# A change to a kernel

A Trainium2 kernel in raw Bass. Each change is traced through the code before it is run; then its result is given, and at the end why.

## The inputs

From the reference program:

~~~python
D_MODEL = 1024
BATCH = 1
SEQ = 1024
DEPTH = 1
PLE_DIM = 256
MLA_HEADS = 8
QK_NOPE = 64
QK_ROPE = 32
V_HEAD = 64
Q_LORA = 384
KV_LORA = 256
ROPE_THETA = 10000.0
Q_BLOCK = 128
SSM_WIDTH = 512
SSM_GROUP = 16
SSM_GROUPS = SSM_WIDTH // SSM_GROUP
SSM_STATE = 64
DT_MIN = 1e-3
DT_MAX = 1e-1
D_FF = 2816
LN_EPS = 1e-5
RMS_EPS = 1e-6
ALPHA = (2.0 * DEPTH) ** 0.25
BETA = (8.0 * DEPTH) ** -0.25
MLA_WIDTH = MLA_HEADS * V_HEAD
SPLIT_POINTS = (Q_LORA,
                Q_LORA + KV_LORA,
                Q_LORA + KV_LORA + QK_ROPE,
                Q_LORA + KV_LORA + QK_ROPE + SSM_WIDTH,
                Q_LORA + KV_LORA + QK_ROPE + SSM_WIDTH + D_MODEL)
IN_COLS = Q_LORA + KV_LORA + QK_ROPE + SSM_WIDTH + 2 * D_MODEL
_first_inputs = first_inputs
_narrow_inputs = first_inputs
CTX_LEN = 256
GRID_W = 64
N_MIXERS = 4
BRANCH_W = D_MODEL // 2
MIX_W = N_MIXERS * BRANCH_W
HEAD_DIM = 64
N_HEADS_A = BRANCH_W // HEAD_DIM
A_CONV = 4
RG_C = 8.0
B_CONV = 3
def setup_inputs(seed=0):
    out = dict(first_inputs(seed))
    for name, value in second_inputs(seed + 1).items():
        if name != "x":
            out[name + "_2"] = value
    return out
def setup_inputs(seed=0):
    import zlib
    import numpy as np
    out = dict(_drawn_inputs(seed))
    spreads = {}
    factors = {'ctx_2': 64.0,
     'c_ctx_2': 64.0,
     'mod_b_2': 8.0,
     'norm_g_2': 8.0,
     'a_wr_2': 64.0,
     'a_br_2': 64.0,
     'a_wi_2': 52.696,
     'a_bi_2': 64.0,
     'a_lam_2': 40.088,
     'b_conv_2': 3.737,
     'c_conv_2': 25.252,
     'c_ln_g_2': 200.0,
     'c_ln_b_2': 200.0,
     'c_pw_2': 7.765,
     'c_pw_b_2': 200.0,
     'd_w_2': 4.682,
     'd_b_2': 200.0,
     'd_scale_2': 31.169,
     'a_conv_2': 8.0}
    for name, (base, spread) in spreads.items():
        noise = np.random.default_rng([zlib.crc32(name.encode()), seed]).standard_normal(out[name].shape)
        drawn = base * np.exp(spread * noise) if base else spread * noise
        out[name] = __import__('jax').numpy.asarray(drawn.astype(out[name].dtype))
    for name, factor in factors.items():
        out[name] = (out[name] * factor).astype(out[name].dtype)
    return out
~~~

## The kernel

This version passes the check below. Parts that the changes do not touch are left out, as marked.

~~~python
import itertools
import numpy as np
import concourse.bass as bass
from concourse import mybir
from concourse.alu_op_type import AluOpType as ALU
F32 = mybir.dt.float32
F32R = mybir.dt.float32r
I32 = mybir.dt.int32
ACT = mybir.ActivationFunctionType
AX = mybir.AxisListType
ALPHA = 2.0 ** 0.25
LN_EPS = 1e-5
# ... lines 13 to 76 left out
        self.n, self.at, self.ends, self.slot, self.before = n, 0, {}, {}, {}
# ... lines 78 to 95 left out
        self.places, self.before, self.raws = (), [], []
# ... lines 97 to 136 left out
        f.before = sorted({lying[p] for p in f.places if p in lying})
# ... lines 138 to 182 left out
def build(nc, t, plan):
# ... lines 184 to 411 left out
    def tensor(e):
# ... lines 413 to 769 left out
        def attention():
# ... lines 771 to 780 left out
                    j = 3 * hd + k
                    u = uq[j // 8]
                    e.wait_ge(w_hi(u), w_lo(u))
                    pairs.append((blk(u, 128 * (j % 8)), (CQ[:, 0, k, half(h)], CQ[:, 1, k, half(h)])))
                e.wait_ge(ac("cq", 2), ve("cq", 2), *misc.free(use))
                mms(group3(PS[:, m, :], pairs)).then_inc(*mm.inc(*use))
                if h and hd in (2, 5, 7):
                    release(uq[(2, 5, 7).index(hd)])
            def pair_k(p, h):
                use = ("hk", p, h)
                m = misc.take(use, (ac, "kf", p, h), (ve, "kh", 2 * p, h))
                pairs = [(blk(uk, 128 * (2 * p + k)), (CKV[:, 0, k, half(h)], CKV[:, 1, k, half(h)])) for k in range(2)]
                e.wait_ge(w_hi(uk), w_lo(uk), ac("ckv", 1), ve("ckv", 1), *misc.free(use))
                mms(group3(PS[:, m, :], pairs)).then_inc(*mm.inc(*use))
                if h and p == 3:
                    release(uk)
            def heads_v(b, i):
                use = ("hv", b, i)
                e.wait_ge(w_hi(uv), w_lo(uv), ac("ckv", 1), ve("ckv", 1))
                if b:
                    misc.take(use, (ve, "vh", b, i))
                    e.wait_ge(*misc.free(use))
                else:
                    e.wait_ge(*[sig(*event) for sig, *event in banks.ends[4 + i]])
                for j in range(2):
                    rows = slice(256 * i + 128 * j, 256 * i + 128 * j + 128)
                    pairs = [((CKV[:, 0, k, rows], CKV[:, 1, k, rows]), blk(uv, 512 * k + 256 * b, 256)) for k in range(2)]
                    done = mms(group3(values_bank(b, i)[:, 256 * j:256 * j + 256], pairs))
                done.then_inc(*mm.inc(*use))
                if b and i == 3:
                    release(uv)
            def scores(n):
                hd, i = n // 8, n % 8
                e.wait_ge(ac("qh", hd, 1), ve("qh", hd, 1), ac("kh", hd, 1), ve("kh", hd, 1), ac("kr"), ve("kr"))
                if n < 2:
                    e.wait_ge(ve("yb", 7, 1), ve("vh", 0, n))
                else:
                    e.wait_ge(ac("ex", n - 2))
                for h in range(2):
                    q = (QH[:, hd % 2, 0, 128 * i:128 * i + 128], QH[:, hd % 2, 1, 128 * i:128 * i + 128])
                    k = (KH[:, hd % 2, 0, half(h)], KH[:, hd % 2, 1, half(h)])
                    done = mms(group3(PS[:, 2 + 2 * (n % 2) + h, :], [(q, k)]))
                done.then_inc(*mm.inc("sc", n))
            def turn(n):
                for g in range(2):
                    e.wait_ge(ac("ex", n), dma("const")("cols"))
                    e.wait_ge(ve("pt", n - 1, g) if n else ve("vh", 0, 2 + g))
                    trs([(PS[:, 6 + g, 128 * k:128 * k + 128], PROB[n % 3][:, g, 128 * k:128 * k + 128], ident[:])
                         for k in range(4)]).then_inc(*mm.inc("tr", n, g))
            def values(j):
                hd, p, use = j // 4, j % 2, ("val", j)
                m = misc.take(use, (ve, "ot", j))
                out, items = PS[:, m, 0:256], []
                for n in range(8):
                    v = VH[:, n, hd % 4]
                    both = (out, v.rearrange("p a d -> p (a d)"), PT[:, p, 0, n, :], n == 0, n == 7)
                    rest = (out[0:64], v[:, 0], PT[:, p, 1, n, :], False, False)
                    items += [rest, both] if n == 7 else [both, rest]
                sums = PS[0:64, m, 256:512]
                e.wait_ge(ve("wt", 2 * j + 1), *misc.free(use))
                mms([(sums[:, 128 * q:128 * q + 128], ones[:, 0:64], weight(2 * j + q), True, True) for q in range(2)])
                e.wait_ge(ac("pt", 2 * j + 1, 1), ve("pt", 2 * j + 1, 1), ve("vh", hd // 4, 3))
                mms(items).then_inc(*mm.inc(*use))
            for h in range(2):
                pair_k(0, h)
            for i in (0, 1):
                heads_v(0, i)
            for h in range(2):
                head_q(0, h)
            for i in (2, 3):
                heads_v(0, i)
            for n in range(67):
                hd, i = n // 8, n % 8
                if 2 <= n < 66:
                    turn(n - 2)
                if n < 64:
                    scores(n)
                if n >= 4 and n % 2 == 0:
                    values((n - 4) // 2)
                if hd < 7 and i in (1, 2):
                    head_q(hd + 1, i - 1)
                if hd in (1, 3, 5) and i in (3, 4):
                    pair_k((hd + 1) // 2, i - 3)
                if n in (34, 35):
                    for q in ((0,), (1, 2, 3))[n - 34]:
                        heads_v(1, q)
            mm.same("att_end")
            for b in range(8):
                banks.ends[b] = ((mm, "att_end"), (ac, "att_end"), (ve, "att_end"))
        def attention_rows():
            for j in range(4):
                u = w.take()
                for m in (2 * j, 2 * j + 1):
                    for h in range(2):
                        use = ("ya", m, h)
                        banks.take(use, (ve, "ya0", m, h))
                        product(u, 512 * (m % 2), 4, OTS[:, 0], OTS[:, 1], h, use, ac("ots", 3, h), ve("ots", 3, h))
                release(u)
        def merge():
            nonlocal side
            def out_product(u, m, h):
                use = ("wo", m, h)
                banks.take(use, (ve, *use))
                product8(u, h, use, "mh", pair=mh_pair, beside=h == 1, within=m in (3, 6) and h == 1 or None)
            us = [w.take() for _ in range(8)]
            us += us[3:] + [w.take() for _ in range(3)]
            for i, (u, (m, h)) in enumerate(zip(us, MERGE)):
                if i == 8:
                    side = merge_norm(0)
                out_product(u, m, h)
                if u not in us[i + 1:]:
                    release(u)
            flush()
            side = merge_norm(1)
        def norm_h(h):
            steps = norm("ln4", h)
            for _ in range(3):
                next(steps)
                yield
            square_sum("h", h, 8, lambda k: SQ[k][:])
            yield
        def embed():
            nonlocal side
            first = {name: w.take() for name in EMBED_UNITS}
            again = {name: w.take() for name in EMBED_UNITS[:5]}
            for n, (m, h) in enumerate(EMBED):
                us = first if n < 12 else again
                up_ = us["ab"[m // 4]]
                use, use2 = ("pg", m, h), ("pp", m, h)
                if n == 8:
                    flush()
                    side = norm_h(0)
                banks.take(use, (ac, *use))
                product8(us[m], h, use, "ln3", beside=True, within=n in (1, 2, 3, 8, 9, 10, 12) or None)
                if h == 1 or m < 4:
                    release(us[m])
                banks.take(use2, (ve, *use2))
                e.wait_ge(w_hi(up_), w_lo(up_), ve("pes", 1, h), *banks.free(use2))
                mms(group3(bank(*use2), [(blk(up_, 256 * (m % 4) + 128 * k), pes(k, h)) for k in range(2)])).then_inc(
                    *mm.inc(*use2))
                if n in (3, 11, 15):
                    release(up_)
        def plane(ct, *names):
            us = [w.take() for _ in names]
            for h in range(2):
                for u, (name, sig, end) in zip(us, names):
                    use = (name, ct, h)
                    banks.take(use, (sig, end, ct, h))
                    product8(u, h, use, "h")
                    if h == 1:
                        release(u)
        def gates(n, ct):
            for s in range(2):
                for q in range(2):
                    use = ("gt", ct, n, s, q)
                    banks.take(use, (ac, *use))
                    e.wait_ge(dma("gw")(ct), ve("xc", n, ct), *banks.free(use))
                    mms([(bank(*use), GW[:, 2 * n + q, :], XC[n][:, half(s)], True, True)]).then_inc(*mm.inc(*use))
        def first_planes():
            steps = norm_h(1)
            names = ("va", ac, "va"), ("dv", ac, "dv"), ("cg", ac, "cg"), ("ca", ve, "uu"), ("bc", ac, "bc")
            us = [w.take() for _ in names]
            for h in range(2):
                if h:
                    banks.skip()
                for i, (u, (name, sig, end)) in enumerate(zip(us, names)):
                    use = (name, 0, h)
                    banks.take(use, (sig, end, 0, h))
# ... lines 949 to 1100 left out
    def scalar(e):
# ... lines 1102 to 1460 left out
        def attention():
# ... lines 1462 to 1467 left out
                    e.wait_ge(ac("qh", hd - 1, h), ve("qh", hd - 1, h))
                else:
                    e.wait_ge(ve("kr0", 1))
                x = HELD[:, h, :]
                act(x[0:64], PS[0:64, misc.slot.get(("hq", hd, h), 0), :], ACT.Copy).then_inc(*ac.inc("qa", hd, h))
                e.wait_ge(ve("qb", hd, h), ac("qa", hd, h))
                if hd > 1:
                    e.wait_ge(mm("sc", 8 * hd - 9))
                act(QH[:, hd % 2, 0, half(h)], x, ACT.Copy).then_inc(*ac.inc("qh", hd, h))
                if h and hd in (2, 5, 7):
                    release(uq[(2, 5, 7).index(hd)])
            def k_out(hd, h):
                dst, p = KH[0:64, hd % 2, 0, half(h)], hd // 2
                if hd > 1:
                    e.wait_ge(mm("sc", 8 * hd - 9))
                if hd % 2:
                    e.wait_ge(ac("kf", p, h))
                    act(dst, KF[:, half(h)], ACT.Copy).then_inc(*ac.inc("kh", hd, h))
                    return
                ps = PS[:, misc.slot.get(("hk", p, h), 0), :]
                e.wait_ge(mm("hk", p, h))
                act(dst, ps[0:64], ACT.Copy).then_inc(*ac.inc("kh", hd, h))
                e.wait_ge(ve("kh", hd - 1, h) if hd else mm("yb", 7, 1))
                act(KF[:, half(h)], ps[64:128], ACT.Copy).then_inc(*ac.inc("kf", p, h))
                if h and hd == 6:
                    release(uk)
            def v_out(b, i):
                e.wait_ge(mm("hv", b, i), mm("val", 15) if b else mm("yb", 7, 1))
                act(VH[:, 2 * i:2 * i + 2, :, 0, :], values_bank(b, i).rearrange(
                    "p (n h d) -> p n h d", n=2, h=4), ACT.Copy).then_inc(*ac.inc("vh", b, i))
                if b and i == 3:
                    release(uv)
            def o_out(j):
                hd, qb = j // 4, j % 4
                e.wait_ge(mm("val", j))
                if hd in (4, 6):
                    e.wait_ge(dma(f"spill_o{hd // 2 - 2}")("o"))
                act(OT[64 * (hd % 2):64 * (hd % 2) + 64, (hd // 2) % 2, 256 * qb:256 * qb + 256],
                    PS[0:64, misc.slot.get(("val", j), 0), 0:256], ACT.Copy).then_inc(*ac.inc("oc", j))
            def o_split(m, hs=(0, 1)):
                for h in hs:
                    e.wait_ge(ve("ot", 8 * m + 5 + 2 * h), mm("hq", 7, 1), mm("hv", 1, 3))
                    if m < 2:
                        e.wait_ge(dma("ob")("ob"))
                    else:
                        e.wait_ge(ac("ots", 1, 1), ve("ots", 1, 1))
                    act(OTS[:, 0, m, half(h)], heads_out(m)[:, half(h)], ACT.Copy).then_inc(*ac.inc("ots", m, h))
            def turn_out(n):
                p, j, o = (n // 2) % 2, n // 2, 128 * (n % 2)
                for g in range(2):
                    e.wait_ge(mm("tr", n, g))
                    if j > 1:
                        e.wait_ge(mm("val", j - 2))
                    else:
                        e.wait_ge(ac("cq", 2), ve("cq", 2), ve("kr", 1, 1))
                    act(PT[:, p, 0, 4 * g:4 * g + 4, o:o + 128], PS[:, 6 + g, :].rearrange("p (k q) -> p k q", q=128),
                        ACT.Copy).then_inc(*ac.inc("pt", n, g))
            def exps(n):
                _, nb, sm, _ = stat(n)
                e.wait_ge(ve("nb", n))
                if n > 2:
                    e.wait_ge(mm("tr", n - 3, 1))
                elif n < 2:
                    e.wait_ge(*[stored("yb", m, h) for m in range(8) for h in range(2)])
                else:
                    e.wait_ge(mm("yb", 7, 1))
                d.activation(PROB[n % 3], PS[:, 2 + 2 * (n % 2):4 + 2 * (n % 2), :], ACT.Exp, bias=nb, scale=SCALE,
                             accum_out=sm).then_inc(*ac.inc("ex", n))
            for h in range(2):
                e.wait_ge(ve("hst"), ve("yb", 7, 1))
                k_out(0, h)
            for h in range(2):
                for q in range(2):
                    e.wait_ge(ve("kr0", h))
                    act(KH[64:128, q, 0, half(h)], LR[0][64:128, half(h)], ACT.Copy).then_inc(*ac.inc("kr", h, q))
            ac.same("kr")
            for i in (0, 1):
                v_out(0, i)
            for h in range(2):
                q_out(0, h)
# ... lines 1548 to 1558 stand in the diff
                    o_split((n - 58) // 2)
                if n and hd < 7:
                    if i in (1, 2):
                        q_out(hd + 1, i - 1)
                    if i in (3, 4):
                        k_out(hd + 1, i - 3)
                if n in (35, 36):
                    for q in range(2):
                        v_out(1, 2 * (n - 35) + q)
                if n == 65:
                    o_split(3, (0,))
            o_out(31)
            o_split(3, (1,))
            ac.same("att_end")
            for i in range(NTMP):
                tmps.ends[i] = ((ac, "att_end"), (ve, "att_end"))
        def attention_rows():
            for j in range(4):
                u = w.take()
                for m in (2 * j, 2 * j + 1):
                    for h in range(2):
                        use = ("ya", m, h)
                        tmps.take(use, (ve, "xs", "mh", m, h), (ac, "xs", "mh", m, h))
                        e.wait_ge(ve("y", m, h))
                        act(MH[:, m, half(h)], tmp(*use), ACT.Copy).then_inc(*ac.inc("xs", "mh", m, h))
                release(u)
        def merge():
            nonlocal side
            us = [w.take() for _ in range(8)]
            us += us[3:] + [w.take() for _ in range(3)]
            for u in us[:3]:
                release(u)
            side = norm("ln2", 0, mm("ya", 7, 1))
            for i, u in enumerate(us[8:]):
                if i in (0, 1, 3, 4, 5):
                    hook()
                release(u)
            flush()
            side = norm("ln2", 1, mm("ya", 7, 1))
        def h_part(k, h):
            use = ("hp", h, k)
            tmps.take(use, (ve, "xs", "h", k, h))
            e.wait_ge(ve("hy", k, h))
            act(XS[:, 0, k, half(h)], tmp(*use), ACT.Identity, bias=SHIFT[:, k, 0:1]).then_inc(*ac.inc("xs", "h", k, h))
        def h_squares(h):
            for k in range(8):
                e.wait_ge(ve("ln4", "y0", k, h), mm("ln4", "var", 7, h))
                act(SQ[k][:], X[:, k, half(h)], ACT.Square, bias=col("ln4_b", k)).then_inc(*ac.inc("sq", "h", h, k))
        def biased(h):
            for k in range(8):
                x = X[:, k, half(h)]
                e.wait_ge(ac("sq", "h", h, k))
                act(x, x, ACT.Identity, bias=col("ln4_b", k)).then_inc(*ac.inc("ln4", "y", k, h))
        def embed():
            nonlocal side
            first = {name: w.take() for name in EMBED_UNITS}
            again = {name: w.take() for name in EMBED_UNITS[:5]}
            halves()
            def scale_x(h):
                for k in range(8):
                    x, j = X[:, k, half(h)], 8 * LNS.index("ln3") + k
                    e.wait_ge(ac("xs", "ln3", k, h), ve("xs", "ln3", k, h), ve("ab"))
                    act(x, x, ACT.Identity, bias=AB[:, j:j + 1], scale=ALPHA).then_inc(*ac.inc("sx", k, h))
            def gate(n):
                m, h = EMBED[n]
                us, use = first if n < 12 else again, ("pg", m, h)
                tmps.take(use, (ve, "pe", m, h))
                e.wait_ge(mm(*use), *tmps.free(use))
                act(tmp(*use), bank(*use), ACT.Sigmoid).then_inc(*ac.inc(*use))
                if h == 1 or m < 4:
                    w.left.add(us[m])
                if n in (3, 11, 15):
                    w.left.add(us["ab"[m // 4]])
                w.limit = w.taken + 4 if n == 15 else len(forms)
                halves()
            scale_x(0)
            hook()
            gate(0)
            hook()
            gate(1)
# ... lines 1639 to 1892 left out
    def vector(e):
# ... lines 1894 to 2184 left out
        def latents():
# ... lines 2186 to 2189 left out
            def normal(name, i0, n, h):
                scale = tmp("rs", name, h)
                rstd(name, h, scale)
                for k in range(n):
                    x = LAT[:, i0 + k, half(h)]
                    e.wait_ge(ve("rs", name, h))
                    stt(x, x, col(name + "_norm_g", k), scale, ALU.mult, ALU.mult).then_inc(*ve.inc("lat", name, k, h))
# ... lines 2197 to 2203 left out
            normal("kv", 1, 2, 0)
            release(us[0])
            normal("kv", 1, 2, 1)
            pump(40)
            release(us[3])
            normal("q", 3, 3, 0)
            release(us[4])
            release(us[5])
            normal("q", 3, 3, 1)
# ... lines 2213 to 2588 left out
                    scan(y, x, b, 0.0).then_inc(*ve.inc("kscan", n, ct))
                e_ = 255 if n == 0 else 0
                e.wait_ge(ve("kscan", n, 3))
                d.tensor_copy(HST[:, 0:4, n:n + 1], KR[n][:, :, e_:e_ + 1]).then_inc(*ve.inc("hst0", n))
            ve.same("hst")
            ssm_rows(3)
        def attention():
            uq = [w.take(), w.take()]
            uk, uv = w.take(), w.take()
            uq.append(w.take())
            def q_out(hd, h):
                x = HELD[:, h, :]
                e.wait_ge(mm("hq", hd, h), dma("cs")("cs"))
                if hd:
                    e.wait_ge(ac("qh", hd - 1, h), ve("qh", hd - 1, h))
                else:
                    e.wait_ge(ve("kr0", 1))
                tt(x[64:128], PS[64:128, misc.slot.get(("hq", hd, h), 0), :], CS[64:128, half(h)], ALU.mult).then_inc(
                    *ve.inc("qb", hd, h))
                e.wait_ge(ac("qh", hd, h), ve("qb", hd, h))
                low(QH[:, hd % 2, 1, half(h)], x, QH[:, hd % 2, 0, half(h)]).then_inc(*ve.inc("qh", hd, h))
                if h and hd in (2, 5, 7):
                    release(uq[(2, 5, 7).index(hd)])
            def k_out(hd, h):
                src = KF[:, half(h)] if hd % 2 else PS[0:64, misc.slot.get(("hk", hd // 2, h), 0), :]
                e.wait_ge(ac("kh", hd, h))
                low(KH[0:64, hd % 2, 1, half(h)], src, KH[0:64, hd % 2, 0, half(h)]).then_inc(*ve.inc("kh", hd, h))
                if h and hd == 6:
                    release(uk)
            def v_out(b, i):
                e.wait_ge(ac("vh", b, i))
                low(VH[:, 2 * i:2 * i + 2, :, 1, :], values_bank(b, i).rearrange(
                    "p (n h d) -> p n h d", n=2, h=4), VH[:, 2 * i:2 * i + 2, :, 0, :]).then_inc(*ve.inc("vh", b, i))
                if b and i == 3:
                    release(uv)
            def o_out(j):
                hd, qb = j // 4, j % 4
                x = OT[64 * (hd % 2):64 * (hd % 2) + 64, (hd // 2) % 2, 256 * qb:256 * qb + 256]
                e.wait_ge(ac("oc", j))
                ps = PS[:, misc.slot.get(("val", j), 0), :]
                tt(x, x, ps[64:128, 0:256], ALU.add).then_inc(*ve.inc("ot0", j))
                e.wait_ge(ve("ot0", j))
                tt(x, x, ps[0:64, 256:512], ALU.mult).then_inc(*ve.inc("ot", j))
            def row_max(n):
                mx, nb, _, _ = stat(n)
                e.wait_ge(mm("sc", n))
                d.tensor_reduce(mx, PS[:, 2 + 2 * (n % 2):4 + 2 * (n % 2), :], AX.XY, ALU.max).then_inc(*ve.inc("mx", n))
                e.wait_ge(ve("mx", n))
                ts(nb, mx, -SCALE, None, ALU.mult).then_inc(*ve.inc("nb", n))
            def normal(n):
                _, _, sm, ri = stat(n)
                e.wait_ge(ac("ex", n))
                d.reciprocal(ri, sm).then_inc(*ve.inc("ri", n))
                e.wait_ge(ve("ri", n), dma("const")("cols"))
                if n > 3:
                    e.wait_ge(mm("val", n // 2 - 2))
                ts(weight(n), ident[:], ri, None, ALU.mult).then_inc(*ve.inc("wt", n))
            def turn_out(n):
                p, o = (n // 2) % 2, 128 * (n % 2)
                for g in range(2):
                    e.wait_ge(ac("pt", n, g))
                    low(PT[:, p, 1, 4 * g:4 * g + 4, o:o + 128], PS[:, 6 + g, :].rearrange("p (k q) -> p k q", q=128),
                        PT[:, p, 0, 4 * g:4 * g + 4, o:o + 128]).then_inc(*ve.inc("pt", n, g))
            def o_split(m, hs=(0, 1)):
                for h in hs:
                    e.wait_ge(ac("ots", m, h))
                    low(OTS[:, 1, m, half(h)], heads_out(m)[:, half(h)], OTS[:, 0, m, half(h)]).then_inc(*ve.inc("ots", m, h))
            for h in range(2):
                k_out(0, h)
            for h in range(2):
                for q in range(2):
                    e.wait_ge(ac("kr", h, q))
                    low(KH[64:128, q, 1, half(h)], LR[0][64:128, half(h)], KH[64:128, q, 0, half(h)]).then_inc(*ve.inc("kr", h, q))
            ve.same("kr")
            for i in (0, 1):
                v_out(0, i)
            for h in range(2):
                q_out(0, h)
            for i in (2, 3):
                v_out(0, i)
# ... lines 2669 to 2679 stand in the diff
                if n and hd < 7:
                    if i in (1, 2):
                        q_out(hd + 1, i - 1)
                    if i in (3, 4):
                        k_out(hd + 1, i - 3)
                if n in (35, 36):
                    for q in range(2):
                        v_out(1, 2 * (n - 35) + q)
                if n == 66:
                    o_split(3, (0,))
            o_out(31)
            o_split(3, (1,))
            ve.same("att_end")
        def attention_rows():
            for j in range(4):
                u = w.take()
                for m in (2 * j, 2 * j + 1):
                    for h in range(2):
                        x = tmp("ya", m, h)
                        e.wait_ge(mm("ya", m, h), dma(f"ga{m}")("ga"), *tmps.free(("ya", m, h)))
                        tt(x, bank("ya", m, h), GA[:, m, half(h)], ALU.mult).then_inc(*ve.inc("ya0", m, h))
                        e.wait_ge(ve("ya0", m, h), dma(f"gyb{m}")("gyb"))
                        tt(x, x, GYB[:, m, half(h)], ALU.add).then_inc(*ve.inc("y", m, h))
                        e.wait_ge(ac("xs", "mh", m, h))
                        low(ML[:, m, half(h)], x, MH[:, m, half(h)]).then_inc(*ve.inc("xs", "mh", m, h))
                release(u)
        def merge():
            nonlocal side
            def x_now(k, h):
                return ve("wo", k, h)
            def out_product(m, h):
                x = XA[:, m, half(h)]
                e.wait_ge(mm("wo", m, h), dma(f"mx{m // 2}")("x"))
                stt(x, x, ALPHA, bank("wo", m, h), ALU.mult, ALU.add).then_inc(*ve.inc("wo", m, h))
                order = [k for k, g in MERGE if g == h]
                norm_add("ln2", order.index(m), h, XA, x_now, ve("cxy", 7), order)
            us = [w.take() for _ in range(8)]
            us += us[3:] + [w.take() for _ in range(3)]
            for i, (u, (m, h)) in enumerate(zip(us, MERGE)):
                if i == 8:
                    side = norm("ln2", 0, XA, x_now)
                for _ in range((2, 0, 0, 1, 1, 1, 0, 0)[i - 8] if h else 0):
                    hook()
                out_product(m, h)
                if u not in us[i + 1:]:
                    release(u)
            flush()
            side = norm("ln2", 1, XA, x_now)
        def h_rows(h):
            def part(k):
                e.wait_ge(ac("xs", "h", k, h))
                stt(XS[:, 1, k, half(h)], tmp("hp", h, k), SHIFT[:, k, 0:1], XS[:, 0, k, half(h)].bitcast(F32),
                    ALU.add, ALU.subtract).then_inc(*ve.inc("xs", "h", k, h))
            rstd("h", h, HX[:, h, :])
            for k in range(8):
                e.wait_ge(ve("gc", 1), ve("rs", "h", h), ac("ln4", "y", k, h), *tmps.free(("hp", h, k)))
                stt(tmp("hp", h, k), X[:, k, half(h)], GC[:, 0, k:k + 1], HX[:, h, :], ALU.mult, ALU.mult).then_inc(
                    *ve.inc("hy", k, h))
                if k:
                    part(k - 1)
                if k % 4 == 3:
                    yield
            part(7)
            yield
        def embed_rows(h):
            for k in range(2):
                hi, lo = pes(k, h)
                e.wait_ge(ac("pes", k, h))
                low(lo, HSf[:, 2 * k + h, 1, 0:512], hi).then_inc(*ve.inc("pes", k, h))
        def embed():
            nonlocal side
            first = {name: w.take() for name in EMBED_UNITS}
            again = {name: w.take() for name in EMBED_UNITS[:5]}
            def x_now(k, h):
                return ve("pe", k, h)
            def add(n):
                m, h = EMBED[n]
                us, s, x = first if n < 12 else again, tmp("pg", m, h), X[:, m, half(h)]
                e.wait_ge(ac("pg", m, h), mm("pp", m, h))
                tt(s, s, bank("pp", m, h), ALU.mult).then_inc(*ve.inc("pp", m, h))
# ... lines 2760 to 3562 left out
~~~

## The check

Each version is built for the chip and then run in the instruction-level simulator with its race detector on. The run must end, and the outputs must be finite and agree with the reference within bounds. A version can fail by a data race, a semaphore race, a deadlock, NaN or inf, wrong values, a read of memory that it has not written, or a refusal by the build. The simulator fills memory that was never written with NaN and refuses most reads of bytes that still belong to an earlier tile.

## Change 1, to the kernel above

~~~diff
--- before.py
+++ after.py
@@ -1548,11 +1548,13 @@
             for i in (2, 3):
                 v_out(0, i)
             for n in range(67):
+                if n % 2 == 1 and n < 65:
+                    exps(n - 1)
+                if 2 <= n < 66:
+                    turn_out(n - 2)
                 if n >= 5 and n % 2 == 1:
                     o_out((n - 5) // 2)
-                if 2 <= n < 66:
-                    turn_out(n - 2)
-                if 1 <= n < 65:
+                if 1 <= n < 65 and n % 2 == 0:
                     exps(n - 1)
                 hd, i = (n - 1) // 8, (n - 1) % 8
                 if n in (58, 60, 62):
@@ -2669,11 +2671,11 @@
             for n in range(67):
                 if 1 <= n < 65:
                     row_max(n - 1)
+                if 2 <= n < 66:
+                    turn_out(n - 2)
+                    normal(n - 2)
                 if n >= 5 and n % 2 == 1:
                     o_out((n - 5) // 2)
-                if 2 <= n < 66:
-                    normal(n - 2)
-                    turn_out(n - 2)
                 if n in (59, 61, 63):
                     o_split((n - 59) // 2)
                 hd, i = (n - 1) // 8, (n - 1) % 8
~~~

### Trace

1. Diff, in order.
 - Scalar `attention` loop: `exps(n-1)` moves to the front of odd trips (`PROB`, score banks 2-5, `ex`). `turn_out(n-2)` now precedes `o_out((n-5)//2)` (`PT`, banks 6/7, `pt`; then `OT`, misc bank, `oc`). Even trips keep `turn_out`, then `exps`.
 - Vector `attention` loop: `turn_out(n-2)` now precedes `normal(n-2)`, and both precede `o_out` (`pt`, `wt`, `ri`, `ot`). No shape, operand or wait changes.

2. Does moving `exps` earlier lose a wait? It still carries `ve("nb", n)` and `mm("tr", n-3, 1)`. At n=5 `exps(4)` needs `tr(1)`, made at tensor trip 3, and `nb(4)`, which needs `sc(4)` from tensor trip 4. `scores(4)` waits for `ex(2)`, issued on scalar trip 3. All of these lie earlier, so it closes. At n=1 `exps(0)` needs `sc(0)` and the `stored` waits, as before. The last odd trip with it, n=63, gives `exps(62)`; n=64 gives `exps(63)`. No index is lost or doubled: odd and even trips together cover 0 to 63.

3. Does the `normal`/`turn_out` swap starve `values`? `values(j)` waits for `wt(2j+1)` and then `pt(2j+1)`. Vector makes both on trip 2j+3, and the tensor engine wants them on trip 2j+4. `turn_out` does not read `ri` or `wt`, so no data depends on the swap.

4. Does `turn_out` ahead of `o_out` close a cycle? `o_out(j)` runs on trip 2j+5 and ends the misc bank of `values(j)` through `misc.take(use, (ve, "ot", j))`. On that trip Scalar's `turn_out(2j+3)` waits for `mm("tr", 2j+3, g)`, issued by the tensor engine at the start of trip 2j+5. So `ot(j)` now needs every tensor instruction of trip 2j+4 to have got past its waits. The question is whether something late in trip 2j+4 needs `ot(j)`.

5. Misc bank count: scores write banks `2 + 2*(n%2) + h`, that is 2 to 5, and turns write 6 and 7. PSUM has 8 banks per partition, as the Trainium skill's PSUM page states, so banks 0 and 1 remain for misc during this loop.

6. Ordinary trips. Trip 8h+2, for h from 1 to 6, issues `values`, then `head_q(.,1)`, which with alternate banks reuses the bank of `head_q(.,0)`. That one ends at `q_out(.,0)` on consumer trip 8h+2, after `turn_out(8h)`, whose turn is at the start of the same tensor trip. No cycle. On trip 8h+3 `pair_k` reuses the bank of the previous `values`; its `ot` needs the turn of trip 8h+3, which precedes `pair_k`. This closes too.

7. The exceptional trip is n=34, with hd=4 and i=2. The tensor engine issues `turn(32)`, `scores(34)`, `values(15)`, `head_q(5, 1)`, and then, from `if n in (34, 35)`, `heads_v(1, 0)`, which does `misc.take(...)` and `e.wait_ge(*misc.free(use))`. That is three misc uses in one trip with two banks. The third must reuse the bank of `values(15)` or of `head_q(5,1)`.

8. Which bank is it? The slot rule is in left-out lines, but either choice can be followed. If it is that of `values(15)`, it waits for `ot(15)`. If it is that of `head_q(5,1)`, it waits for `q_out(5,1)`, which stands on consumer trip 35 after `turn_out(33)`.

9. `ot(15)`: vector trip 35 runs `row_max(34)`, then `turn_out(33)`, then `normal(33)`, then `o_out(15)`. `turn_out(33)` waits for `ac("pt", 33, 0)`. Scalar trip 35 runs `exps(34)`, which passes, and then `turn_out(33)`, which waits for `mm("tr", 33, 0)`. `turn(33)` is on tensor trip 35, behind `heads_v(1, 0)`. Scalar's `o_out(15)`, which makes `oc(15)`, is also behind its `turn_out(33)`.

10. The ring is therefore: `heads_v(1,0)` → `ot(15)` → vector `turn_out(33)` → `pt(33)` → scalar `turn_out(33)` → `tr(33)` → behind `heads_v(1,0)`. In the old order `o_out(15)` came before `turn_out(33)` on both engines, and `values(15)` needed only `pt(31)` and `wt(31)`, so the bank came free. The step 8 alternative would block as well.

11. Weighing: no earlier trip shows a race or a stale read, since the waits travel with their instructions. The ring at trip 34 does not depend on timing, only on the program order of each queue. The forecast is that the three engines stop there.

Verdict before the run: it deadlocks (chance of passing: 4 in 100).

### Result

The version deadlocked.

~~~text
DeadlockException: Deadlock detected!
simulate(): machine quiescent with 56 timeline(s) still parked — deadlock:
  core 0 I-19542: parked on SemWait { wait: SyncWait { sync_type: semaphore, id: 100, ant_name: Some("matmul_done"), wait_mode: sem_ge_imm, wait_value: Some(696), wait_reg: None }, receive_overhead_ns: 8 }
  core 0 I-26207: parked on SemWait { wait: SyncWait { sync_type: semaphore, id: 101, ant_name: Some("activation_done"), wait_mode: sem_ge_imm, wait_value: Some(585), wait_reg: None }, receive_overhead_ns: 7 }
[cut]
~~~

## Trying a fix

Step 10's ring fits: `matmul_done` 696 is likely Scalar's wait for `tr(33)`, `activation_done` 585 likely Vector's for `pt(33)`; the cut hides the tensor wait. `heads_v(1, 0)` must follow `turn(33)`. Moving it to trip 35 supplies that and keeps every reordered line.

~~~diff
--- before.py
+++ after.py
@@ -862,6 +862,6 @@
                 if hd in (1, 3, 5) and i in (3, 4):
                     pair_k((hd + 1) // 2, i - 3)
-                if n in (34, 35):
-                    for q in ((0,), (1, 2, 3))[n - 34]:
+                if n == 35:
+                    for q in range(4):
                         heads_v(1, q)
             mm.same("att_end")
~~~

`turn(33)` and `scores(35)` now precede all four `heads_v(1, q)`. Their banks come free at `ot(15)`, `q_out(5, 1)`, `vh(1, 0)` and `vh(1, 1)`, all made on consumer trip 35. The misc order is unchanged, and `values(16)` still follows. Ordinary trips with `head_q` or `pair_k` close. The risk is a left-out slot rule, or a race that the deadlock hid; both look small. Chance of passing: 88 in 100.

The patched version passed the check.

The pass bears out the cause: with `heads_v(1, 0)` behind `turn(33)` the ring is gone, and no second fault shows. It was not run on a chip. The patch cures the fault and keeps every reordered line. It gives up only issuing `heads_v(1, 0)` on trip 34, ahead of `turn(33)`. That its bank is freed by `ot(15)`, and who parked on the two named semaphores, rest on left-out lines.

## Why change 1 failed

The deciding rule comes from the code: each queue meets its waits in program order, and a misc bank is taken again only after the end event of its last use. In the passing kernel `o_out(15)` stood before `turn_out(33)` on both engines, so `ot(15)` did not depend on `turn(33)` and the bank came free.

A chip would hang too (not run): the Trainium skill's hang-debugging page lists unsatisfiable semaphore waits as a cause of hangs.

The trace in hindsight. The forecast was right. Steps 7 to 10 decided it. Step 10 says `values(15)` "needed only `pt(31)` and `wt(31)`"; the code also has it wait for `ve("vh", 0, 3)` (`hd` is 3) and `*misc.free(use)`. The ring is unaffected.

Steps 5 to 8 rest on left-out lines for the two-bank misc pool and its slot choice. Step 8 left open which bank is reused. Given two banks, the passing kernel settles it: `q_out(5, 1)` already stood after `turn_out(33)` on vector trip 35 there, so waiting for that bank would have deadlocked before the change. The bank is that of `values(15)`.

To carry over. When a consumer that frees a rotating PSUM bank is moved behind another wait, check on every trip, above all where the producer takes more banks than usual, that the new wait's signal does not depend on anything queued behind the take that needs the freed bank.
